# A change to a kernel

A Trainium2 kernel in raw Bass. Each change is traced through the code before it is run; then its result is given, and at the end why.

## The inputs

From the reference program:

~~~python
D_MODEL = 1024
BATCH = 1
SEQ = 256
DEPTH = 1
FOURIER_GROUPS = 4
FOURIER_GROUP_DIM = 128
D_FOURIER = FOURIER_GROUPS * FOURIER_GROUP_DIM
D_CONV = D_MODEL
CONV_WIDTH = 3
N_BRANCHES = 2
D_IN_PROJ = D_FOURIER + 3 * D_CONV + N_BRANCHES * D_MODEL
N_EXPERTS = 16
EC_CAPACITY = 2
D_EXPERT = 2048
N_MOD = 6
RMS_EPS = 1e-6
HEAD_DIM = 64
NSA_HEADS = 8
NSA_KV_GROUPS = 2
NSA_HPG = NSA_HEADS // NSA_KV_GROUPS
NSA_WIDTH = NSA_HEADS * HEAD_DIM
NSA_KV_WIDTH = NSA_KV_GROUPS * HEAD_DIM
CMP_LEN = 32
CMP_STRIDE = 16
CMP_HIDDEN = 2 * HEAD_DIM
SLC_BLOCK = 64
SLC_TOPN = 16
WINDOW = 512
MOBA_HEADS = 8
MOBA_WIDTH = MOBA_HEADS * HEAD_DIM
MOBA_BLOCK = 256
MOBA_TOPK = 3
TOTAL_HEADS = NSA_HEADS + MOBA_HEADS
Q_CHUNK = 32
COL_WIDTHS = (NSA_WIDTH, 6 * NSA_KV_WIDTH, 3 * NSA_HEADS, NSA_WIDTH, 3 * MOBA_WIDTH, MOBA_WIDTH, 2 * D_MODEL)
IN_COLS = NSA_WIDTH + 6 * NSA_KV_WIDTH + 3 * NSA_HEADS + NSA_WIDTH + 3 * MOBA_WIDTH + MOBA_WIDTH + 2 * D_MODEL
DEPTH_3 = 2
def setup_inputs(seed=0):
    out = dict(first_inputs(seed))
    for name, value in second_inputs(seed + 1).items():
        if name != "x":
            out[name + "_2"] = value
    for name, value in third_inputs(seed + 2).items():
        if name != "x":
            out[name + "_3"] = value
    return out
def setup_inputs(seed=0):
    import zlib
    import numpy as np
    out = dict(_drawn_inputs(seed))
    spreads = {}
    factors = {'g_norm_mix': 3.807,
     'b_gate': 8.0,
     'g_norm_moe': 5.534,
     'b_router': 8.0,
     'cmp_pe_k_2': 8.0,
     'na_rpb_3': 6.211,
     'diff_lambda_3': 6.296,
     'diff_subln_3': 2.78,
     'mla_q_norm_3': 8.0,
     'mla_kv_norm_3': 8.0}
    for name, (base, spread) in spreads.items():
        noise = np.random.default_rng([zlib.crc32(name.encode()), seed]).standard_normal(out[name].shape)
        drawn = base * np.exp(spread * noise) if base else spread * noise
        out[name] = __import__('jax').numpy.asarray(drawn.astype(out[name].dtype))
    for name, factor in factors.items():
        out[name] = (out[name] * factor).astype(out[name].dtype)
    return out
~~~

## The kernel

This version passes the check below. Parts that the changes do not touch are left out, as marked.

~~~python
import math
from contextlib import ExitStack
import numpy as np
import concourse.bass as bass
from concourse import mybir
ALU = mybir.AluOpType
ACT = mybir.ActivationFunctionType
AX_X = mybir.AxisListType.X
F32 = mybir.dt.float32
F32R = mybir.dt.float32r
P = 128
T = 256
TT = T // P
D = 1024
# ... lines 15 to 21 left out
RINGM = 6
BIG = 1e30
NHEAD = 16
HD = 64
NCMP = (T - 32) // 16 + 1
# ... lines 27 to 33 stand in the diff
NA_SPAN = T // GRID_W
REL = 2 * T
NAREL = 2 * GRID_W
def t5_bucket(rel):
    nb, exact = 16, 8
    side = np.where(rel > 0, nb, 0)
    n = np.abs(rel)
    q = np.maximum(n, 1).astype(np.float32) / np.float32(exact)
    large = exact + (np.log(q) / np.float32(math.log(1024 / exact)) * np.float32(nb - exact)).astype(np.int32)
    return side + np.where(n < exact, n, np.minimum(large, nb - 1))
def build_constants():
    c = {}
    tok = np.arange(T)
    c["ident"] = np.eye(P)
    c["ones"] = np.ones((P, P))
    q, k = tok[:, None], tok[None, :]
    causal = np.where(q >= k, (q - k).astype(np.float64), BIG)
    c["dist"] = np.concatenate([causal[:P, :P], causal[P:, :]], axis=1)
    end = np.arange(16) * 16 + 31
    dc = np.where((q >= end[None, :]) & (np.arange(16)[None, :] < NCMP), (q - end[None, :]).astype(np.float64), BIG)
    c["cmpdist"] = dc.reshape(TT, P, 16).transpose(1, 0, 2).reshape(P, 32)
    c["cmpvalid"] = (tok >= 31).astype(np.float64).reshape(TT, P).T
    col = np.arange(GRID_W)
    start = np.clip(col - NA_COLS // 2, 0, GRID_W - NA_COLS)
    out = ~((col[None, :] >= start[:, None]) & (col[None, :] < start[:, None] + NA_COLS))
    c["nawin"] = np.tile(np.where(out, BIG, 0.0), (2, NA_SPAN))
    half = 16
    freq = np.float32(10000.0) ** (-np.arange(half, dtype=np.float32) / np.float32(half))
    ang = (tok.astype(np.float32)[:, None] * freq[None, :]).astype(np.float32)
    for n, f in (("cos", np.cos), ("sin", np.sin)):
# ... lines 64 to 69 stand in the diff
    mult = sum(((np.abs(rel) <= w // 2) & (rel % d == 0)).astype(np.int64) for w, d in NDIL)
    add = np.zeros((P, REL))
    add[4:8] = np.where(mult > 0, -np.log(np.maximum(mult, 1)), BIG)
    names = list(c)
    kept = np.concatenate([c[n] for n in names], axis=1).astype(np.float32)
    at, pos = {}, 0
    for n in names:
        at[n] = (pos, c[n].shape[1])
        pos += c[n].shape[1]
    a = 2 * np.pi * (np.outer(tok, tok) % T) / T
    s = 1.0 / math.sqrt(T * P)
    dft_s = np.concatenate([np.cos(a) * s, np.sin(a) * s], axis=1).reshape(TT, P, 2 * T).transpose(1, 0, 2)
    b = 2 * np.pi * (np.outer(np.arange(P), np.arange(P)) % P) / P
    dft = np.concatenate([dft_s.reshape(P, TT * 2 * T), np.cos(b), -np.sin(b)], axis=1).astype(np.float32)
    return kept, at, dft, np.concatenate([hot, add], axis=1).astype(np.float32)
def slope(i):
    return float(np.float32(2.0 ** (-8.0 * (i + 1) / NHEAD)))
# ... lines 87 to 107 left out
AT = {n: i for i, n in enumerate(PIECES)}
# ... lines 109 to 112 left out
LAT = {n: i for i, n in enumerate(LP)}
# ... lines 114 to 137 left out
def parted(n, count):
    return [("part", n, r, count) for r in range(count)] + [("piece", n)]
def woven(pieces, count, jobs):
    out, done, total = [], 0, len(pieces) * count
    for i, n in enumerate(pieces):
        for r in range(count):
            out.append(("part", n, r, count))
            if r == count - 1:
                out.append(("piece", n))
            upto = len(jobs) * (i * count + r + 1) // total
            out += [("job", j) for j in jobs[done:upto]]
            done = upto
    return out
# ... lines 151 to 180 left out
CH2 += [("kc", U2AT["kv"], KT, 512, 0, 256, 0, "kc"), ("ksvs", U2AT["kv"], KT, 512, 256, 256, 0, "vs"),
        ("kw", U2AT["kvwg"], KT, 280, 0, P, 0, "kw"), ("vwg", U2AT["kvwg"], KT, 280, P, P + 24, 0, "vw")]
# ... lines 183 to 189 left out
CH3 += [(n, L3AT[("win1", "win3", "win4", "win5")[i // 2]], KT, 512, 256 * (i % 2), 256, 0, n)
        for i, n in enumerate(("qa0", "ka0", "va0", "qb0", "kb0", "vb0", "qc0", "kc0"))]
CH3 += [("vc0", L3AT["win2"], KT, 256, 0, 256, 0, "vc0")]
CH3 += [(f"wo3_{h}", L3AT[f"wo{h // 2}"], KT, 512, 256 * (h % 2), 256, 0, f"wo3_{h}") for h in range(4)]
CH3 += [(f"gu{i}", L3AT[f"gu{i // 2}"], KT, 512, 256 * (i % 2), 256, 0, f"gu{i}") for i in range(22)]
# ... lines 195 to 207 stand in the diff
    full = []
    for item in plan:
        full.append(item)
        if item[0] == "part" and item[1] in own[1:]:
# ... lines 212 to 219 left out
PLAN2 = with_splits(PLAN2, CH2, None)
PLAN3 = with_splits(PLAN3, CH3, 34)
WOVEN3 = PLAN3.index(("part", "qb0", 0, 8))
def program(nc, a, cst_at, out):
    with ExitStack() as ctx:
        def sb(name, cols, parts=P):
            return ctx.enter_context(nc.sbuf_tensor(name, [parts, cols], F32))[:, :]
        def sem(name):
            return ctx.enter_context(nc.semaphore(name))
        def dram(name, shape):
            return nc.dram_tensor(name, shape, F32, kind="Internal").ap()
        def twice(name, cols):
            with nc.sbuf_tensor(name, [P, cols], F32) as t:
                t = t[:, :]
            return t, ctx.enter_context(nc.sbuf_tensor(name + "_r", [P, cols], F32R))[:, :]
# ... lines 235 to 243 left out
        psum = ctx.enter_context(nc.psum_tensor("psum", [P, 8, 512], F32))[:, :, :]
        def K(name):
            o, n = cst_at[name]
            return cst[:, o:o + n]
        def R(at, kt, c=2):
            return arena_r[:, at:at + c * kt * T].rearrange("p (c k t) -> p c k t", c=c, k=kt)
        ident, ones = K("ident"), K("ones")
        class Place:
            def __init__(self, at):
                self.at = at
            def __call__(self, n):
                self.at += n
                assert self.at <= ARENA, self.at
                return arena[:, self.at - n:self.at]
# ... lines 258 to 311 left out
        top8 = pm(8)
        pp = pm((NE + 1) * 4).rearrange("p (e t c) -> p e t c", e=NE + 1, t=TT)
        cur = pm(4)
        p2 = Place(D)
        zA = p2(D).rearrange("p (t n) -> p t n", t=TT)
# ... lines 317 to 327 stand in the diff
        qbT = p2(4 * T).rearrange("p (k t) -> p k t", k=4)
        vbn = p2(TT * 512).rearrange("p (t n) -> p t n", t=TT)
        zB = p2(TT * 512).rearrange("p (t n) -> p t n", t=TT)
        oA = p2(TT * 512).rearrange("p (t n) -> p t n", t=TT)
        oB = p2(TT * 512).rearrange("p (t n) -> p t n", t=TT)
        mAT = p2(KT * T).rearrange("p (k t) -> p k t", k=KT)
        mBT = p2(KT * T).rearrange("p (k t) -> p k t", k=KT)
        xn3 = mAT.rearrange("p k t -> p (k t)").rearrange("p (t d) -> p t d", t=TT)
        mixn = mBT.rearrange("p k t -> p (k t)").rearrange("p (t d) -> p t d", t=TT)
        ksP = arena[:, 0:4 * T].rearrange("p (f g t) -> p f g t", f=2, g=2)
        kwP = p2(4 * T).rearrange("p (f g t) -> p f g t", f=2, g=2)
        kbP = p2(8 * T).rearrange("p (m f t) -> p m f t", m=4, f=2)
        kcP = p2(64).rearrange("p (f n) -> p f n", f=2)
        yjunk = arena[:, 3 * D:5 * D].rearrange("p (t d) -> p t d", t=TT)
# ... lines 342 to 347 stand in the diff
        q3 = p3(4 * T).rearrange("p (k t) -> p k t", k=4)
        kdP = p3(8 * T).rearrange("p (m f c t) -> p m f c t", m=2, f=2, c=2)
        knP = arena[:, 2 * D:3 * D].rearrange("p (m f t) -> p m f t", m=2, f=2)
        mixR = R(3 * D, KT)
        actR = R(3 * D, FT)
# ... lines 353 to 369 left out
        p3.at = act_end
        t5b = p3(8 * TT * T).rearrange("p (h t n) -> p h t n", h=8, t=TT)
        pj.at = p3.at
# ... lines 373 to 376 left out
        def small(n, _p=[0]):
            _p[0] += n
            assert _p[0] <= 512
            return stat[:, _p[0] - n:_p[0]]
        neghalf = small(2)
        mod = small(48)
        Am, Bm, Af = small(8), small(8), small(8)
        ssq, rstd = small(2), small(2)
        ssq4 = small(8)
        rsum, rrec = small(2), small(2)
        negmax = small(2)
        jmin, jsum, jrec = small(4), small(4), small(4)
        lamneg = small(LAYERS)
        lamsum = small(4)
        lamexp = small(4)
        subg = small(LAYERS * HD).rearrange("p (l n) -> p l n", l=LAYERS)
        hstat = small(16)
        hrstd = small(8)
# ... lines 395 to 400 stand in the diff
        na_rep = dram("na_rep", (LAYERS * 4 * 7, GRID_W * NAREL))
        w_ready = [sem(f"w_ready{i}") for i in range(RING)]
        wm_ready = [sem(f"wm_ready{i}") for i in range(RINGM)]
        w2_ready = [sem(f"w2_ready{i}") for i in range(RING)]
        c_high = [sem(f"c_high{i}") for i in range(3)]
# ... lines 406 to 408 left out
        g_ready = sem("g_ready")
        g_free = [sem(f"g_free{i}") for i in range(4)]
# ... lines 411 to 437 left out
        pad2_set, pad3_set = sem("pad2_set"), sem("pad3_set")
# ... lines 439 to 441 left out
        y_out = sem("y_out")
        merge_done = sem("merge_done")
        act_done = sem("act_done")
        k_s, k_min, k_exp, k_t, k_p, k_o, k_done = (sem(n) for n in ("k_s", "k_min", "k_exp", "k_t", "k_p", "k_o", "k_done"))
# ... lines 446 to 451 stand in the diff
            return ring[:, (n % m) * SLOT:(n % m + 1) * SLOT]
        def chunk(blk, c):
            _, n, kt, width, c0, cols, at, _ = (CH1, CH2, CH3)[blk][c]
            lo = (n % RING) * SLOT + at
            w, low = (t[:, lo:lo + kt * width].rearrange("p (k c) -> p k c", k=kt)[:, :, c0:c0 + cols]
# ... lines 457 to 459 left out
            return w, high, low
# ... lines 461 to 468 left out
        def piece(eng, i, l=None):
            if l is None:
                eng.wait_ge(g_ready, i + 1)
            else:
                eng.wait_ge(g3_ready, l * LPN + (i + 1))
        def bank_free(eng, i, l=None):
            if i >= 4:
                if l is None:
                    eng.wait_ge(g_free[i % 4], i // 4)
                else:
                    eng.wait_ge(g3_free[i % 4], l * BANK3[i % 4] + i // 4)
        def taken(eng, *idx, l=None):
            for i in sorted({i % 4: i for i in sorted(idx)}.values()):
                if l is None:
                    eng.wait_ge(g_free[i % 4], i // 4 + 1)
                else:
                    eng.wait_ge(g3_free[i % 4], l * BANK3[i % 4] + (i // 4 + 1))
        def G(i):
            return psum[:, i % 4, :]
# ... lines 488 to 498 left out
        class Splitter:
# ... lines 500 to 506 left out
            def half(self, c, i):
                self.split(c, i)
                self.next = c + i
        class High(Splitter):
            def split(self, c, i):
# ... lines 512 to 522 left out
                w, high, _ = chunk(blk, c)
                k = halves(blk, c)[i]
                nc.scalar.copy(high[:, k, :], w[:, k, :]).then_inc(c_high[blk], 1)
        class Low(Splitter):
            def split(self, c, i):
                blk, l = self.blk, self.l
                w, high, low = chunk(blk, c)
# ... lines 530 to 532 left out
                nc.vector.tensor_tensor(low[:, k, :], w[:, k, :], high[:, k, :].bitcast(F32),
                                        ALU.subtract).then_inc(c_low[blk], 1)
        def job3(j, l):
            kind, h, c, t = JOBS3[j]
            qs = slice(t * P, t * P + P)
            if kind == "mla":
                return dict(q=qmT[0:96, h, qs], k=kmT[0:96, h, :], widths=[P] * TT, bias=None,
                            v=[vd[:, i, h * HD:h * HD + HD] for i in range(TT)],
                            out=mix[:, t, 768 + h * HD:832 + h * HD], coef=None, first=True)
            b = ("na", "diff", "dil").index(kind)
            kp = kdP[:, h // 2, h % 2, c, :] if kind == "diff" else knP[:, h // 2, h % 2, :]
            bias = nab[:, h, t, :] if kind == "na" else t5b[:, h + 4 * (kind == "dil"), t, :]
            return dict(q=q3[:, 2 * (kind == "diff") + h // 2, qs], k=kp, widths=[P] * TT,
                        bias=bias, v=[v3[:, b, i, h * HD:h * HD + HD] for i in range(TT)],
                        out=mix[:, t, 256 * b + h * HD:256 * b + h * HD + HD],
                        coef=lamneg[:, bass.ds(l, 1)] if c else None, first=c == 0)
        def job2(j):
            br, h, t = JOBS2[j]
            g = h // 4
            qs = slice(t * P, t * P + P)
# ... lines 553 to 562 stand in the diff
                            out=out_, coef=None, first=True)
            kk, vv, i = (ksP, vs, 1) if br == "slc" else (kwP, vw, 2)
            return dict(q=qaT[:, h // 2, qs], k=kk[:, h % 2, g, 0:nk], widths=[P] * (t + 1), dist=dist,
                        slope=slope(2 * h), v=[vv[:, u, g * HD:g * HD + HD] for u in range(t + 1)],
                        out=out_, coef=gn[:, t, 8 * i + h:8 * i + h + 1], first=False)
        block = ctx.enter_context(nc.Block())
        @block.sync
        def _(sp):
            sp.dma_start(cst, a["c_kept"]).then_inc(in_cst, 16)
            def unit(n, *moves):
                if n >= RING:
                    sp.wait_ge(g_ready, LAST[n - RING] + 1)
# ... lines 575 to 583 left out
            def win(i):
# ... lines 585 to 590 left out
            for i in range(11):
                win(i)
                if i == 0:
# ... lines 594 to 600 left out
                    sp.dma_start(gbc, a["g_final"].unsqueeze(0).partition_broadcast(P).squeeze(1)).then_inc(in_moe, 16)
# ... lines 602 to 622 left out
            for i in [(N_MOE + j) % RING for j in range(RING)] + [RING]:
                prev = max(n for n in range(N_MOE) if n % RING == i) if i < RING else N_MOE - 1
                sp.wait_ge(g_ready, LAST[prev] + 1)
# ... lines 626 to 636 left out
            def unit2(name, *moves):
# ... lines 638 to 640 left out
                else:
                    sp.wait_ge(g_ready, LAST2[n - RING] + 1)
# ... lines 643 to 666 left out
            for l in range(LAYERS):
                def unit3(name, *moves):
                    n = L3AT[name]
                    if n < RING and l == 0:
                        prev = max(m for m in LAST2 if m % RING == n)
                        sp.wait_ge(g_ready, LAST2[prev] + 1)
# ... lines 673 to 715 left out
        def _(pool):
# ... lines 717 to 722 left out
            def rstd_of(k):
# ... lines 724 to 727 left out
                nc.gpsimd.tensor_scalar(rstd, ssq, 1.0 / D, EPS, ALU.mult, ALU.add).then_inc(n_ms, 1)
# ... lines 729 to 743 left out
            pool.dma_start(na_rep.rearrange("r (q n) -> r q n", q=GRID_W),
                           na_row.unsqueeze(1).broadcast_to([56, GRID_W, NAREL])).then_inc(rel_na, 16)
            pool.wait_ge(rel_st, 16)
            pool.dma_start(t5_rep[:, 0:P * REL].rearrange("r (q n) -> r q n", q=P),
                           t5_row.unsqueeze(1).broadcast_to([8, P, REL])).then_inc(rel_rep, 16)
            pool.wait_ge(rel_na, 16 * 10)
            rstd_of(1)
            pool.wait_ge(n_xn, 2)
            nc.gpsimd.memset(acc.rearrange("p t d -> p (t d)"), 0.0).then_inc(e_acc, 1)
            pool.wait_ge(e_sel, 1)
# ... lines 754 to 759 stand in the diff
            rstd_of(3)
            def bias_loads(l):
                for h in range(4):
                    for t in range(TT):
# ... lines 764 to 772 left out
            def roots(dst_, src, widths, sq, ms, need, at):
                pool.wait_ge(sq, need)
                for lo, hi, w in widths:
# ... lines 776 to 780 left out
            for l in range(LAYERS):
# ... lines 782 to 790 left out
                roots(hrstd, hstat, [(0, 8, HD)], d_sq, d_ms, l + 1, l + 1).then_inc(d_rstd, 1)
                roots(rstd, ssq, [(0, 2, D)], n3_sq, n3_ms, l * 4 + 4, l * 2 + 2).then_inc(n3_rstd, 1)
            pool.dma_start(gbc, a["final_norm_3"].unsqueeze(0).partition_broadcast(P).squeeze(1)).then_inc(in_fin, 16)
            roots(rstd, ssq, [(0, 2, D)], n3_sq, n3_ms, LAYERS * 4 + 2, LAYERS * 2 + 1).then_inc(n3_rstd, 1)
        @block.scalar
        def _(act):
# ... lines 797 to 821 left out
            def ada_part(u):
# ... lines 823 to 826 left out
                nc.scalar.copy(part[:, p % 2, :], G(i)).then_inc(g_free[i % 4], 1)
            act.wait_ge(v_cols, 1)
            act.wait_ge(consts_set, 2)
            nc.scalar.activation(csil[:, :, 0:1], vec1[:, 64:72].unsqueeze(2), ACT.Silu).then_inc(c_act, 1)
# ... lines 831 to 833 left out
            nc.scalar.activation(lamexp, lamsum, ACT.Exp).then_inc(lam_e, 1)
# ... lines 835 to 838 left out
            for i in (AT["uf0"], AT["uf1"]):
# ... lines 840 to 842 left out
                nc.scalar.copy(uf[:, :, 256 * h:256 * h + 256],
                               G(i).rearrange("p (t n) -> p t n", t=TT)).then_inc(g_free[i % 4], 1)
            for g in range(4):
                i = AT[f"dfta{g}"]
                piece(act, i)
                nc.scalar.copy(Bcs[:, g, :], G(i)).then_inc(g_free[i % 4], 1)
            for nm, dstT in (("v", vT), ("b", bT)):
                for h in range(4):
# ... lines 851 to 853 left out
                    nc.scalar.copy(dstT[:, 2 * h:2 * h + 2, :],
                                   G(i).rearrange("p (k t) -> p k t", k=2)).then_inc(g_free[i % 4], 1)
# ... lines 856 to 861 left out
            for b, (nm, dstT) in enumerate((("ga", gaT), ("gb", gbT))):
                for h in range(4):
# ... lines 864 to 870 left out
                    o.then_inc(g_free[i % 4], 1)
# ... lines 872 to 884 left out
            for h in (1, 3):
# ... lines 886 to 891 left out
                o.then_inc(g_free[i % 4], 1)
# ... lines 893 to 896 left out
            with act.Fori(0, NE) as e:
                act.wait_ge(e_gath, e + 1)
                nc.scalar.copy(xg, psum[:, 3, 0:T]).then_inc(e_xg, 1)
                act.wait_ge(e_unit, e * UPE + 4)
                nc.scalar.activation(sil, psum[:, 0, :], ACT.Silu).then_inc(e_sil, 1)
                act.wait_ge(e_hTp, e + 1)
                nc.scalar.copy(hT.rearrange("p s n -> p (s n)"), psum[:, 3, :]).then_inc(e_hT, 1)
                act.wait_ge(e_unit, e * UPE + UPE)
                nc.scalar.copy(ysb, psum[:, 2, 0:T]).then_inc(e_y, 1)
# ... lines 906 to 911 left out
            def take(name, d, func=ACT.Copy, scale=1.0, src=None, l=None):
                i = AT[name] if l is None else LAT[name]
                piece(act, i, l)
                src = G(i) if src is None else src(G(i))
                free = g_free if l is None else g3_free
                return nc.scalar.activation(d, src, func, scale=scale).then_inc(free[i % 4], 1)
            def two(g):
                return g.rearrange("p (k n) -> p k n", k=2)
            SC = HD ** -0.5
            for h in range(2):
                high.ahead(C2AT[f"qa{h}"])
                take(f"qa{h}", qaT[:, 2 * h:2 * h + 2, :], scale=-SC, src=two)
            high.ahead(C2AT["kc"])
            high.ahead(C2AT["ksvs"])
            take("vs", vs, src=lambda g: two(g[:, 0:2 * P]))
            high.ahead(C2AT["kw"])
            high.ahead(C2AT["vwg"])
            i = AT["vw"]
            piece(act, i)
            nc.scalar.copy(vw, two(G(i)[:, 0:2 * (P + 24)])[:, :, 0:P])
# ... lines 932 to 938 stand in the diff
            i = AT["kcT"]
            piece(act, i)
# ... lines 941 to 947 stand in the diff
                nk = sum(J["widths"])
                nc.scalar.activation(sbuf[:, b, 0:nk], sbuf[:, b, 0:nk], ACT.Exp, bias=jmin[:, b:b + 1], scale=-1.0,
                                     accum_out=jsum[:, b:b + 1]).then_inc(exps, 1)
            def probs_of(j, J, turned, used, probs, base=0, pbuf=pbuf):
                b = j % 2
                act.wait_ge(turned, base + (j + 1))
                if j >= 2:
                    act.wait_ge(used, base + (j - 1))
# ... lines 956 to 962 stand in the diff
                    if n >= 2:
                        probs_of(n - 2, job2(n - 2), j_t, j_o, j_p)
                    exp_of(n, job2(n), j_min, j_exp)
# ... lines 966 to 971 stand in the diff
                    take(n, zB[:, :, 256 * h:256 * h + 256], ACT.Silu, src=two)
                elif n[:2] == "qb":
                    take(n, qbT[:, 2 * h:2 * h + 2, :], scale=-SC, src=two)
                elif n[:2] == "kb":
                    i = AT[n]
                    piece(act, i)
                    for f in range(2):
                        o = nc.scalar.copy(kbP[HD * f:HD * f + HD, 2 * h:2 * h + 2, f, :], two(G(i)[HD * f:HD * f + HD, :]))
                    o.then_inc(g_free[i % 4], 1)
                elif n[:2] == "vb":
                    take(n, vbn[:, :, 256 * h:256 * h + 256], src=two)
                else:
                    take(n, (mAT if n[1] == "A" else mBT)[:, 2 * h:2 * h + 2, :], src=two)
            for j in (NJ2 - 2, NJ2 - 1):
# ... lines 986 to 1076 left out
        def _(pe):
            def mm(o, l, r, s=True, e=True):
                return nc.tensor.matmul(o, l, r, start=s, stop=e)
            def unit(n):
                pe.wait_ge(w_ready[n % RING], landed(n))
            def ready(o, l):
                return o.then_inc(g_ready if l is None else g3_ready, 1)
# ... lines 1084 to 1144 left out
            nc.tensor.transpose(psum[:, 5, 128:206], vrow[0:78, 1, :], ident[0:78, 0:78]).then_inc(v_used, 1)
            pe.wait_ge(in_rel, 48)
            mm(psum[0:8, 7, :], t5tab[0:32, :], t5hot[0:32, :]).then_inc(v_used, 1)
            pe.wait_ge(rel_src, 1)
            pe.wait_ge(c_act, 1)
            def mod_second(u):
# ... lines 1151 to 1155 left out
                else:
# ... lines 1157 to 1159 left out
                    mm(psum[:, 6 + r % 2, :], ones, part[:, ADA_AT[u] % 2, :]).then_inc(mod_mm, 1)
            def mod_first(u):
# ... lines 1162 to 1168 left out
                o.then_inc(g_ready, 1)
# ... lines 1170 to 1183 left out
            for g in range(4):
# ... lines 1185 to 1188 left out
                o.then_inc(g_ready, 1)
            for h in range(2):
# ... lines 1191 to 1197 left out
                o.then_inc(g_ready, 1)
# ... lines 1199 to 1225 left out
            o.then_inc(g_ready, 1)
# ... lines 1227 to 1231 left out
            o.then_inc(g_ready, 1)
# ... lines 1233 to 1237 left out
            o.then_inc(g_ready, 1)
# ... lines 1239 to 1243 left out
            o.then_inc(g_ready, 1)
# ... lines 1245 to 1307 left out
            for c in range(2):
                w = W(U2AT["w1"], 16, P, 2048 * c)
                for l in range(4):
                    for j in range(4):
                        o = mm(G(i)[32 * j:32 * j + 32, c * P:c * P + P], kb2[:, c, 4 * l + j, :], w[:, 4 * l + j, :],
                               l == 0, l == 3)
            o.then_inc(g_ready, 1)
            rows3(AT["za0"], 1, "za0", xs)
            i = AT["hk"]
            bank_free(pe, i)
            taken(pe, AT["hp"])
            for c in range(2):
                o = mm(G(i)[:, 32 * c:32 * c + 32], hkp[:, c * P:c * P + P], K("fold"))
            o.then_inc(g_ready, 1)
            rows3(AT["za1"], 1, "za1", xs)
            taken(pe, AT["hk"])
            i = AT["kcT"]
            bank_free(pe, i)
            w = slot(U2AT["kvwg"])[:, KT * 280:KT * 280 + 3 * HD]
# ... lines 1327 to 1335 stand in the diff
                mm(psum[:, 4 + j % 2, 0:sum(J["widths"])], J["q"], J["k"]).then_inc(s_, 1)
            def turn(j, J, x_, p_, t_, base=0, sbuf=sbuf):
                pe.wait_ge(x_, base + (j + 1))
                if j >= 1:
                    pe.wait_ge(p_, base + j)
                at = 0
                for i, w in enumerate(J["widths"]):
                    c = i * P
                    o = nc.tensor.transpose(psum[0:w, 6, c:c + P], sbuf[:, j % 4, at:at + w], ident)
                    at += w
                o.then_inc(t_, 1)
            def values(j, J, p_, d_, o_, base=0, pbuf=pbuf):
                pe.wait_ge(p_, base + (j + 1))
                if j >= 1:
                    pe.wait_ge(d_, base + j)
                n = len(J["widths"])
                for i, w in enumerate(J["widths"]):
# ... lines 1353 to 1361 stand in the diff
                    if n >= 2:
                        turn(n - 2, job2(n - 2), j_exp, j_p, j_t)
                    if n >= 3:
                        values(n - 3, job2(n - 3), j_p, j_done, j_o)
                    continue
                if kind == "part":
                    r, count = rest
                    (cols3 if n[0] in "mqk" else rows3)(AT[n], 1, n, xs, r=r, count=count)
            for j in (NJ - 2, NJ - 1):
                turn(j, job2(j), j_exp, j_p, j_t)
                values(j - 1, job2(j - 1), j_p, j_done, j_o)
            values(NJ - 1, job2(NJ - 1), j_p, j_done, j_o)
            for h in range(4):
# ... lines 1375 to 1383 left out
                o.then_inc(g_ready, 1)
            for q in range(2):
                for b, nm in ((0, "wa"), (1, "wb")):
                    for h in (2 * q, 2 * q + 1):
                        cols3(AT[f"{nm}{h}"], 1, f"{nm}{h}", (yR[:, 0], yR[:, 1]), k0=4 * b,
                              first=AT[f"yt{2 * b}"] if h == 0 else None)
            for h in range(4):
                rows3(AT[f"wo2_{h}"], 1, f"wo2_{h}", xs, counted=m_done if h == 0 else None)
            with pe.Fori(0, LAYERS) as l:
# ... lines 1393 to 1398 left out
                win = ("qa0", "ka0", "va0", "qb0", "kb0", "vb0", "qc0", "kc0", "vc0", "cq")
                done = set()
                for kind, n, *rest in PLAN3:
                    if kind == "job":
                        br = JOBS3[n][0]
# ... lines 1404 to 1417 left out
                    if n in win:
                        (rows3 if n[0] == "v" or n == "cq" else cols3)(i, 2, n, xs, l, r=r, count=count,
                                                                       first=LAT["n4_0"] if n == "cq" else None)
# ... lines 1421 to 1458 left out
                for h in range(4):
                    rows3(LAT[f"wo3_{h}"], 2, f"wo3_{h}", (mixR[:, 0], mixR[:, 1]), l,
                          first=LAT["mix0"] if h == 0 else None)
# ... lines 1462 to 1481 left out
        def _(dve):
# ... lines 1483 to 1490 left out
            def modulated(first, A, B, l=None, whole=None):
                for h in range(4):
# ... lines 1493 to 1505 left out
                    o.then_inc((g_free if l is None else g3_free)[i % 4], 1)
# ... lines 1507 to 1515 left out
            v.tensor_copy(vec2, psum[:, 5, 128:206]).then_inc(v_cols, 1)
            dve.wait_ge(v_used, 2)
            dve.wait_ge(in_rel, 48)
            v.scalar_tensor_tensor(t5vec[0:8, :], psum[0:8, 7, :], -1.0, diladd[0:8, :], ALU.mult,
                                   ALU.add).then_inc(rel_src, 1)
# ... lines 1521 to 1526 left out
            v.tensor_reduce(lamsum, lamprod.rearrange("p l c n -> p (l c) n"), AX_X, ALU.add).then_inc(lam_s, 1)
# ... lines 1528 to 1534 left out
            def gate_half(r):
                dve.wait_ge(mod_mm, ADA_AT[GATE_UNITS[r]] + 1)
                g = (gate_m, gate_f)[r // 2][:, 512 * (r % 2):512 * (r % 2) + 512]
                v.tensor_tensor(g, psum[:, 6 + r % 2, :], g, ALU.add).then_inc(mod_done, 1)
# ... lines 1539 to 1543 left out
            low = Low(dve, 0)
# ... lines 1545 to 1550 left out
            for h in range(2):
                i = AT[f"dftb{h}"]
                piece(dve, i)
                parts(pair(G(i)), (fmR[:, 0], fmR[:, 1]), slice(2 * h, 2 * h + 2)).then_inc(g_free[i % 4], 1)
# ... lines 1555 to 1560 left out
            for h in range(4):
# ... lines 1562 to 1568 left out
                v.tensor_tensor(cv[:, 2 * h:2 * h + 2, 1:T + 1], pair(G(i)), vT[:, 2 * h:2 * h + 2, :],
                                ALU.mult).then_inc(g_free[i % 4], 1)
# ... lines 1571 to 1594 left out
            for nm, gate in (("wf", gaT), ("wc", gbT)):
                for h in range(4):
# ... lines 1597 to 1602 left out
                    v.tensor_tensor(g, pair(G(i)), g, ALU.mult).then_inc(g_free[i % 4], 1)
# ... lines 1604 to 1610 left out
            for h in range(4):
# ... lines 1612 to 1616 left out
                v.tensor_tensor(mt, G(i).rearrange("p (t n) -> p t n", t=TT),
                                gate_m[:, c].unsqueeze(1).broadcast_to([P, TT, 256]), ALU.mult).then_inc(g_free[i % 4], 1)
                v.drain()
                v.tensor_tensor(x[:, :, c], x[:, :, c], mt, ALU.add).then_inc(x1_done, 1)
            dve.wait_ge(x1_sq, 4)
            v.tensor_reduce(ssq, ssq4.rearrange("p (t h) -> p t h", t=TT), AX_X, ALU.add).then_inc(x1_red, 1)
            normed(1, xn2)
            for h in (0, 2):
# ... lines 1625 to 1630 left out
                o.then_inc(g_free[i % 4], 1)
            i = AT["rt"]
            piece(dve, i)
            v.tensor_copy(lgp, G(i)[:, 0:T]).then_inc(g_free[i % 4], 1)
# ... lines 1635 to 1637 left out
            v.tensor_tensor(lg, G(i)[:, 0:TT * NE].rearrange("p (t e) -> p t e", t=TT),
                            brow.unsqueeze(1).broadcast_to([P, TT, NE]), ALU.add).then_inc(g_free[i % 4], 1)
            v.drain()
            v.tensor_reduce(negmax, lg, AX_X, ALU.max, negate=True).then_inc(r_lg, 1)
# ... lines 1642 to 1650 left out
            v.tensor_copy(work[0:NE, :], G(i)[0:NE, 0:T]).then_inc(g_free[i % 4], 1)
# ... lines 1652 to 1661 left out
            v.scalar_tensor_tensor(cnt[0:NE, :], mk[0:NE, :], -1000.0, cnt[0:NE, :], ALU.mult, ALU.add).then_inc(r_sel, 1)
# ... lines 1663 to 1666 left out
            v.tensor_copy(pp[:, 0:NE, :, 0], G(i)[:, 0:TT * NE].rearrange("p (t e) -> p e t", t=TT)).then_inc(g_free[i % 4], 1)
# ... lines 1668 to 1677 left out
            with dve.Fori(0, NE) as e:
# ... lines 1679 to 1685 left out
                v.tensor_tensor(xeT.rearrange("p (j c) n -> p j c n", j=4), xs_e, per_k[1], ALU.add).then_inc(e_xe, 1)
                dve.wait_ge(e_selTp, e + 1)
                v.tensor_copy(selT, psum[:, 2, 0:T]).then_inc(e_selT, 1)
# ... lines 1689 to 1691 left out
                v.tensor_tensor(gu, sil, psum[:, 1, :], ALU.mult).then_inc(e_gu, 1)
# ... lines 1693 to 1698 left out
            for t in range(TT):
                v.tensor_tensor(acc[:, t, :], acc[:, t, :], gate_f, ALU.mult)
                v.drain()
                v.tensor_tensor(x[:, t, :], x[:, t, :], acc[:, t, :], ALU.add).then_inc(x2_done, 1)
            low = Low(dve, 1)
# ... lines 1704 to 1714 left out
            def doubled(name, d):
# ... lines 1716 to 1720 left out
                o.then_inc(g_free[i % 4], 1)
# ... lines 1722 to 1727 left out
            o.then_inc(g_free[i % 4], 1)
            v.memset(kb2.rearrange("p c l n -> p (c l) n")[:, :, 2 * NCMP:32], 0.0)
            v.drain()
            for c in range(2):
                for g in range(2):
                    for u in range(2):
                        src = k2[:, c, g, 16 * u:16 * u + 16 * NCMP].rearrange("p (n r o) -> p r n o", r=8, o=2)[:, :, :, 0]
                        d = kb2[:, c, 8 * u:8 * u + 8, g * NCMP:g * NCMP + NCMP]
                        pe_ = vec2[:, 46 + 16 * c + 8 * u:54 + 16 * c + 8 * u].unsqueeze(2).broadcast_to([P, 8, NCMP])
                        o = v.tensor_tensor(d, src, pe_, ALU.add)
            o.then_inc(kb_done, 1)
            dve.wait_ge(pad2_set, 4)
            doubled("ks", ksP)
            low.ahead(C2AT["ksvs"])
            doubled("kw", kwP)
            low.ahead(C2AT["kw"])
            low.ahead(C2AT["vwg"])
            i = AT["hp"]
            piece(dve, i)
            v.tensor_copy(hkp, G(i)[:, 0:2 * P]).then_inc(g_free[i % 4], 1)
            low.ahead(C2AT["za0"])
            low.ahead(C2AT["za1"])
# ... lines 1750 to 1756 stand in the diff
                scored = psum[:, 4 + j % 2, 0:nk]
                dve.wait_ge(s_, base + (j + 1))
                if j >= 4:
                    dve.wait_ge(t_, base + (j - 3))
                if "dist" in J:
                    v.scalar_tensor_tensor(sbuf[:, b, 0:nk], J["dist"], J["slope"], scored, ALU.mult, ALU.add)
                    v.drain()
                    v.tensor_reduce(jmin[:, b:b + 1], sbuf[:, b, 0:nk], AX_X, ALU.min).then_inc(m_, 1)
                elif J["bias"] is None:
                    v.tensor_copy(sbuf[:, b, 0:nk], scored)
                    v.tensor_reduce(jmin[:, b:b + 1], scored, AX_X, ALU.min).then_inc(m_, 1)
                else:
                    v.memset(spare[:, j:j + 1], 0.0)
                    v.tensor_tensor_reduce(sbuf[:, b, 0:nk], scored, J["bias"], 1.0, 3e38,
                                           ALU.add, ALU.min, jmin[:, b:b + 1]).then_inc(m_, 1)
            def finish(j, J, x_, o_, d_, base=0):
                b = j % 4
                dve.wait_ge(x_, base + (j + 1))
                v.reciprocal(jrec[:, b:b + 1], jsum[:, b:b + 1])
                v.drain()
                if J["coef"] is not None:
                    v.tensor_tensor(jrec[:, b:b + 1], jrec[:, b:b + 1], J["coef"], ALU.mult)
                    v.drain()
                dve.wait_ge(o_, base + (j + 1))
                if J["first"]:
                    v.tensor_scalar(J["out"], psum[:, 7, 0:HD], jrec[:, b:b + 1], None, ALU.mult).then_inc(d_, 1)
                else:
# ... lines 1784 to 1790 stand in the diff
                        finish(n - 3, job2(n - 3), j_exp, j_o, j_done)
                    if n == len(NSA_JOBS) + 4:
                        v.drain()
                        taken(dve, AT["za0"], AT["za1"])
# ... lines 1795 to 1800 stand in the diff
                low.half(*behind.pop(0))
            for j in range(NJ2 - 3, NJ2):
                finish(j, job2(j), j_exp, j_o, j_done)
            v.drain()
            taken(dve, AT["zb0"], AT["zb1"])
            v.tensor_tensor(oB, oB, zB, ALU.mult).then_inc(y_done, 1)
            for h in range(4):
                i = AT[f"yt{h}"]
                piece(dve, i)
                parts(pair(G(i)), (yR[:, 0], yR[:, 1]), slice(2 * h, 2 * h + 2)).then_inc(g_free[i % 4], 1)
            low.ahead(C2AT["mB3"])
            for q in range(2):
                for nm, gate in (("wa", mAT), ("wb", mBT)):
                    for h in (2 * q, 2 * q + 1):
# ... lines 1815 to 1819 left out
                        v.tensor_tensor(g, pair(G(i)), g, ALU.mult).then_inc(g_free[i % 4], 1)
# ... lines 1821 to 1834 left out
            v.tensor_tensor(x, x, mixn, ALU.add).then_inc(x4_done, 1)
# ... lines 1836 to 1842 left out
            def head_squares():
# ... lines 1844 to 1846 left out
                v.tensor_reduce(hstat[:, 0:8], hsq.rearrange("p t h n -> p (t h) n"), AX_X, ALU.add).then_inc(d_sq, 1)
# ... lines 1848 to 1856 left out
            with dve.Fori(0, LAYERS) as l:
# ... lines 1858 to 1869 left out
                low = Low(dve, 2, l)
# ... lines 1871 to 1874 left out
                behind = []
                for at, (kind, n, *_) in enumerate(PLAN3):
# ... lines 1877 to 1915 left out
                    elif n == "uq1":
# ... lines 1917 to 1924 left out
                        v.tensor_tensor(x2, rp[:, 2, :, :, :], rp[:, 3, :, :, :], ALU.add).then_inc(rope_q, 1)
                    elif n == "ukv1":
# ... lines 1927 to 1931 left out
                        wide = [rk[:, c, :, :].unsqueeze(2).broadcast_to([P, TT, 4, 16]) for c in range(4)]
                        v.tensor_tensor(kcat[:, :, :, 64:80], wide[0], wide[1], ALU.subtract)
                        v.tensor_tensor(kcat[:, :, :, 80:96], wide[2], wide[3], ALU.add).then_inc(rope_k, 1)
# ... lines 1935 to 1943 left out
                for h in range(4):
# ... lines 1945 to 1947 left out
                    v.tensor_tensor(x[:, :, c], G(i).rearrange("p (t n) -> p t n", t=TT), x[:, :, c],
                                    ALU.add).then_inc(g3_free[i % 4], 1)
# ... lines 1950 to 1966 left out
                for q in range(4):
# ... lines 1968 to 1970 left out
                    v.tensor_tensor(xs, G(i), xs, ALU.add).then_inc(g3_free[i % 4], 1)
# ... lines 1972 to 1989 left out
    arrays.update(c_kept=kept, c_dft=dft, c_rel=rel)
# ... lines 1991 to 1996 left out
~~~

## The check

Each version is built for the chip and then run in the instruction-level simulator with its race detector on. The run must end, and the outputs must be finite and agree with the reference within bounds. A version can fail by a data race, a semaphore race, a deadlock, NaN or inf, wrong values, a read of memory that it has not written, or a refusal by the build. The simulator fills memory that was never written with NaN and refuses most reads of bytes that still belong to an earlier tile. The race detector takes semaphore waits and drains, with what follows from them, as order. Queue order serves between TensorE's matmuls and transposes, except in the row-tile case below; on another engine it does not order a compute instruction's write after an earlier compute instruction's read, whatever the distance. It also counts as data races, when nothing orders them, two engines on one PSUM bank and 32-partition quadrant, reads included; two matmuls from different row tiles of one tiling mode into one bank and quadrant; and two Pool instructions in which different Q7 cores both read or both write the same 16 partitions, the cores being counted from each operand's start partition. A wait on an engine's compute instruction covers its earlier compute instructions. Most reads of SBUF or PSUM bytes last written under another tensor's name are refused, padding included.

## Change 1, to the kernel above

~~~diff
--- before.py
+++ after.py
@@ -27,7 +27,7 @@
 DFF = ((8 * D + 3 * 256 - 1) // (3 * 256)) * 256
 FT = DFF // P
 LAYERS = 2
-ARENA = 21624
+ARENA = 21616
 GATE_UNITS = (4, 5, 10, 11)
 NDIL = ((128, 1), (512, 4), (2048, 16))
 GRID_W, NA_ROWS, NA_COLS = 64, 8, 16
@@ -64,6 +64,7 @@
         c[n] = f(ang.astype(np.float64)).reshape(TT, P, half).transpose(1, 0, 2).reshape(P, TT * half)
     c["slots"] = np.tile(np.arange(CAP) - 999.0, (P, 4))
     c["fold"] = (np.arange(P)[:, None] % 32 == np.arange(32)[None, :]).astype(np.float64)
+    c["pick"] = (np.arange(P)[:, None] // 16 == np.arange(8)[None, :]).astype(np.float64)
     rel = np.arange(REL) - (T - 1)
     hot = np.zeros((P, REL))
     hot[t5_bucket(rel), np.arange(REL)] = 1.0
@@ -195,13 +196,14 @@
 CH3 += [(f"dn{i}", L3AT[f"dn{i // 2}"], 2, D, 0, D, 2 * D * (i % 2), f"dn{i}") for i in range(11)]
 assert len(CH3) % 2 == 0
 C1AT, C2AT, C3AT = ({c[0]: i for i, c in enumerate(ch)} for ch in (CH1, CH2, CH3))
-NSA_JOBS = [(br, h, t) for h in range(8) for br in ("cmp", "slc", "win") for t in range(TT)]
+NSA_JOBS = [(br, h, t) for h in range(8) for br in ("slc", "win") for t in range(TT)]
 MOBA_JOBS = [("moba", h, t) for h in range(8) for t in range(TT)]
 JOBS2 = NSA_JOBS + MOBA_JOBS
 _tail = (names("qb", 2) + names("kb", 2) + names("vb", 2) + names("zb", 2) + names("mA", 4)
          + names("mB", 4))
 NJ2 = len(JOBS2)
-PLAN2 = woven(_tail, 4, range(NJ2))
+PLAN2 = ([("wide", "scores", t) for t in range(TT)] + parted("qb0", 4) + [("wide", "turn", t) for t in range(TT)]
+         + parted("qb1", 4) + [("wide", "values", t) for t in range(TT)] + woven(_tail[2:], 4, range(NJ2)))
 def with_splits(plan, chunks, after):
     last = {c[7]: i for i, c in enumerate(chunks)}
     own = [item[1] for item in plan if item[0] == "piece" and item[1] in last]
@@ -317,11 +319,16 @@
         p2.at = 3 * D
         qaT = p2(4 * T).rearrange("p (k t) -> p k t", k=4)
         yR = R(3 * D, KT)
+        wide = Place(p2.at)
         k2 = p2(2 * 2 * T).rearrange("p (c g t) -> p c g t", c=2, g=2)
+        vwide = wide(8 * HD).rearrange("p (h n) -> p h n", h=8)
+        swide = wide(TT * 8 * 16).rearrange("p (t h n) -> p t h n", t=TT, h=8)
+        pwide = wide(TT * P).rearrange("p (t n) -> p t n", t=TT)
+        assert wide.at <= p2.at
         kb2 = p2(2 * 16 * 32).rearrange("p (c l n) -> p c l n", c=2, l=16)
         hkp = mt2[:, 0:2 * P]
         hk = p2(64).rearrange("p (c n) -> p c n", c=2)
-        vcn = p2(2 * HD).rearrange("p (g n) -> p g n", g=2)
+        hkw = p2(2 * HD).rearrange("p (h n) -> p h n", h=8)
         vs = p2(TT * P).rearrange("p (t n) -> p t n", t=TT)
         vw = p2(TT * P).rearrange("p (t n) -> p t n", t=TT)
         gn = p2(TT * 24).rearrange("p (t n) -> p t n", t=TT)
@@ -342,6 +349,7 @@
         pj = Place(p2.at)
         sbuf = pj(4 * T).rearrange("p (b n) -> p b n", b=4)
         pbuf = pj(2 * T).rearrange("p (b n) -> p b n", b=2)
+        bwide = pj(TT * 8 * 16).rearrange("p (t h n) -> p t h n", t=TT, h=8)
         p3 = Place(0)
         nab = p3(8 * T).rearrange("p (h t n) -> p h t n", h=4, t=TT)
         p3.at = 3 * D
@@ -395,6 +403,7 @@
         halfs = small(8)
         subl = small(HD)
         spare = small(NJ3)
+        wmin, wrec = (small(TT * 8).rearrange("p (t h) -> p t h", t=TT) for _ in range(2))
         t5_row = dram("t5_row", (8, REL))
         t5_rep = dram("t5_rep", (8, (P + 1) * REL))
         na_row = dram("na_row", (LAYERS * 4 * 7, NAREL))
@@ -446,6 +455,8 @@
         in_post = sem("in_post")
         kb_done, gn_done, m_done, y_done, x4_done = (sem(n) for n in ("kb_done", "gn_done", "m_done", "y_done", "x4_done"))
         j_s, j_min, j_exp, j_t, j_p, j_o, j_done = (sem(n) for n in ("j_s", "j_min", "j_exp", "j_t", "j_p", "j_o", "j_done"))
+        q_bias, q_s, q_min, q_exp, q_norm, q_t, q_p, q_o, q_done = (
+            sem(n) for n in ("q_bias", "q_s", "q_min", "q_exp", "q_norm", "q_t", "q_p", "q_o", "q_done"))
         s_out = sem("s_out")
         rel_src = sem("rel_src")
         def slot(n, m=RING):
@@ -553,10 +564,6 @@
             out_ = (oB if br == "moba" else oA)[:, t, h * HD:h * HD + HD]
             dist = K("dist")[:, 0:P] if t == 0 else K("dist")[:, P:P + T]
             nk = P * (t + 1)
-            if br == "cmp":
-                return dict(q=qaT[:, h // 2, qs], k=kcP[:, h % 2, g * NCMP:(g + 1) * NCMP], widths=[NCMP],
-                            dist=K("cmpdist")[:, 16 * t:16 * t + NCMP], slope=slope(2 * h),
-                            v=[vcn[0:NCMP, g, :]], out=out_, coef=gn[:, t, h:h + 1], first=True)
             if br == "moba":
                 return dict(q=qbT[:, h // 2, qs], k=kbP[:, h // 2, h % 2, 0:nk], widths=[P] * (t + 1), dist=dist,
                             slope=slope(2 * h + 1), v=[vbn[:, i, h * HD:h * HD + HD] for i in range(t + 1)],
@@ -754,6 +761,12 @@
             for pad in (arena[:, 0:4 * T], kwP.rearrange("p f g t -> p (f g t)"), kbP.rearrange("p m f t -> p (m f t)"),
                         kcP.rearrange("p f n -> p (f n)")):
                 nc.gpsimd.memset(pad, 0.0).then_inc(pad2_set, 1)
+            nc.gpsimd.memset(hkw.rearrange("p h n -> p (h n)"), 0.0).then_inc(pad2_set, 1)
+            for t in range(TT):
+                for h in range(8):
+                    o = nc.gpsimd.tensor_scalar(bwide[:, t, h, 0:NCMP], K("cmpdist")[:, 16 * t:16 * t + NCMP],
+                                                slope(2 * h), None, ALU.mult)
+            o.then_inc(q_bias, 1)
             rstd_of(2)
             pool.wait_ge(x3_done, TT)
             pool.dma_start(gbc, a["norm_post_2"].partition_broadcast(P).squeeze(1)).then_inc(in_post, 16)
@@ -932,7 +945,15 @@
             take("vw", gn, ACT.Sigmoid, src=lambda g: two(g[:, 0:2 * (P + 24)])[:, :, P:P + 24])
             high.ahead(C2AT["za0"])
             take("za0", zA[:, :, 0:256], ACT.Silu, src=two)
-            take("hk", hk[:, :, 0:2 * NCMP], ACT.Silu, src=lambda g: two(g[:, 0:64])[:, :, 0:2 * NCMP])
+            act.wait_ge(pad2_set, 5)
+            i = AT["hk"]
+            piece(act, i)
+            nc.scalar.activation(hk[:, 0, 0:2 * NCMP], G(i)[:, 0:2 * NCMP], ACT.Silu)
+            for g in range(2):
+                o = nc.scalar.activation(hkw[:, 4 * g:4 * g + 4, 0:NCMP],
+                                         G(i)[:, 32 + g * NCMP:32 + (g + 1) * NCMP].unsqueeze(1).broadcast_to([P, 4, NCMP]),
+                                         ACT.Silu)
+            o.then_inc(g_free[i % 4], 1)
             high.ahead(C2AT["za1"])
             take("za1", zA[:, :, 256:512], ACT.Silu, src=two)
             act.wait_ge(pad2_set, 4)
@@ -941,7 +962,6 @@
             for f in range(2):
                 o = nc.scalar.copy(kcP[HD * f:HD * f + HD, f, 0:2 * NCMP], G(i)[HD * f:HD * f + HD, 0:2 * NCMP])
             o.then_inc(g_free[i % 4], 1)
-            take("vcn", vcn[0:NCMP, :, :], src=lambda g: two(g[0:NCMP, 0:2 * HD]))
             def exp_of(j, J, mins, exps, base=0, sbuf=sbuf):
                 b = j % 4
                 act.wait_ge(mins, base + (j + 1))
@@ -956,7 +976,7 @@
                 w = J["widths"]
                 d = pbuf[0:w[0], b, 0:len(w) * P]
                 nc.scalar.copy(d, psum[0:w[0], 6, 0:len(w) * P]).then_inc(probs, 1)
-            for kind, n, *_ in PLAN2:
+            for kind, n, *rest in PLAN2:
                 if kind == "part":
                     continue
                 if kind == "job":
@@ -966,6 +986,16 @@
                     continue
                 if kind == "split":
                     high.half(*n)
+                    continue
+                if kind == "wide":
+                    t = rest[0]
+                    if n == "scores":
+                        act.wait_ge(q_min, t + 1)
+                        nc.scalar.activation(swide[:, t, :, 0:NCMP], swide[:, t, :, 0:NCMP], ACT.Exp,
+                                             scale=-1.0).then_inc(q_exp, 1)
+                    elif n == "turn":
+                        act.wait_ge(q_t, t + 1)
+                        nc.scalar.copy(pwide[:, t, :], psum[:, 6, t * P:t * P + P]).then_inc(q_p, 1)
                     continue
                 h = int(n[-1])
                 if n[:2] == "zb":
@@ -1327,9 +1357,7 @@
             mm(G(i)[:, 0:2 * NCMP], w[:, 0:P], hk[:, 0, 0:2 * NCMP]).then_inc(g_ready, 1)
             i = AT["vcn"]
             bank_free(pe, i)
-            for g in range(2):
-                o = mm(G(i)[0:NCMP, g * HD:g * HD + HD], hk[:, 1, g * NCMP:g * NCMP + NCMP], w[:, P:P + HD])
-            o.then_inc(g_ready, 1)
+            mm(G(i)[:, 0:HD], hkw.rearrange("p h n -> p (h n)"), w[:, P:P + HD]).then_inc(g_ready, 1)
             def scores(j, J, s_, m_, base=0):
                 if j >= 2:
                     pe.wait_ge(m_, base + (j - 1))
@@ -1353,9 +1381,29 @@
                     o = mm(psum[:, 7, 0:HD], pbuf[0:w, j % 2, i * P:i * P + P], J["v"][i], i == 0, i == n - 1)
                 o.then_inc(o_, 1)
             NJ = len(JOBS2)
-            taken(pe, *[AT[n] for n in ("qa0", "qa1", "ks", "kw", "vs", "vw", "kcT", "vcn")])
+            taken(pe, *[AT[n] for n in ("qa0", "qa1", "kcT")])
             for kind, n, *rest in PLAN2:
+                if kind == "wide":
+                    t = rest[0]
+                    if n == "scores":
+                        for m in range(4):
+                            s_ = psum[:, 4 + t, 32 * m:32 * m + 32].rearrange("p (f n) -> p f n", f=2)[:, :, 0:NCMP]
+                            g = m // 2
+                            o = mm(s_, qaT[:, m, t * P:t * P + P], kcP[:, :, g * NCMP:(g + 1) * NCMP])
+                        o.then_inc(q_s, 1)
+                    elif n == "turn":
+                        pe.wait_ge(q_norm, t + 1)
+                        nc.tensor.transpose(psum[:, 6, t * P:t * P + P], swide[:, t, :, :].rearrange("p h n -> p (h n)"),
+                                            ident).then_inc(q_t, 1)
+                    else:
+                        pe.wait_ge(q_p, TT)
+                        taken(pe, AT["vcn"])
+                        mm(psum[:, 7 - t, :], pwide[:, t, :], vwide.rearrange("p h n -> p (h n)")).then_inc(q_o, 1)
+                    continue
                 if kind == "job":
+                    if n == 0:
+                        taken(pe, *[AT[m] for m in ("ks", "kw", "vs", "vw")])
+                        pe.wait_ge(q_done, TT)
                     if n == len(NSA_JOBS):
                         taken(pe, *[AT[m] for m in ("qb0", "qb1", "kb0", "kb1", "vb0", "vb1")])
                     scores(n, job2(n), j_s, j_min)
@@ -1750,7 +1798,34 @@
             taken(dve, AT["vw"])
             for t in range(TT):
                 o = v.tensor_scalar(gn[:, t, 0:8], gn[:, t, 0:8], K("cmpvalid")[:, t:t + 1], None, ALU.mult)
+            v.memset(swide.rearrange("p t h n -> p (t h) n")[:, :, NCMP:16], 0.0)
+            dve.wait_ge(q_bias, 1)
+            i = AT["vcn"]
+            piece(dve, i)
+            v.tensor_tensor(vwide, G(i)[:, 0:HD].unsqueeze(1).broadcast_to([P, 8, HD]),
+                            K("pick").unsqueeze(2).broadcast_to([P, 8, HD]), ALU.mult).then_inc(g_free[i % 4], 1)
             v.drain()
+            def per_head(ap, t):
+                return ap[:, t, :].unsqueeze(2).broadcast_to([P, 8, NCMP])
+            def wide_least(t):
+                d = swide[:, t, :, 0:NCMP]
+                dve.wait_ge(q_s, t + 1)
+                s_ = psum[:, 4 + t, 0:P].rearrange("p (h n) -> p h n", h=8)[:, :, 0:NCMP]
+                v.tensor_tensor(d, s_, bwide[:, t, :, 0:NCMP], ALU.add)
+                v.drain()
+                v.tensor_reduce(wmin[:, t, :], d, AX_X, ALU.min)
+                v.drain()
+                v.tensor_tensor(d, d, per_head(wmin, t), ALU.subtract).then_inc(q_min, 1)
+            def wide_norm(t):
+                d = swide[:, t, :, 0:NCMP]
+                dve.wait_ge(q_exp, t + 1)
+                v.tensor_reduce(wrec[:, t, :], d, AX_X, ALU.add)
+                v.drain()
+                v.reciprocal(wrec[:, t, :], wrec[:, t, :])
+                v.drain()
+                v.tensor_tensor(wrec[:, t, :], wrec[:, t, :], gn[:, t, 0:8], ALU.mult)
+                v.drain()
+                v.tensor_tensor(d, d, per_head(wrec, t), ALU.mult).then_inc(q_norm, 1)
             def least(j, J, s_, t_, m_, base=0, sbuf=sbuf):
                 b = j % 4
                 nk = sum(J["widths"])
@@ -1784,7 +1859,7 @@
                     v.scalar_tensor_tensor(J["out"], psum[:, 7, 0:HD], jrec[:, b:b + 1], J["out"],
                                            ALU.mult, ALU.add).then_inc(d_, 1)
             behind = []
-            for kind, n, *_ in PLAN2:
+            for kind, n, *rest in PLAN2:
                 if kind == "job":
                     least(n, job2(n), j_s, j_t, j_min)
                     if n >= 3:
@@ -1795,6 +1870,16 @@
                         v.tensor_tensor(oA, oA, zA, ALU.mult).then_inc(y_done, 1)
                     if behind:
                         low.half(*behind.pop(0))
+                elif kind == "wide":
+                    if n == "scores":
+                        wide_least(rest[0])
+                    elif n == "turn":
+                        wide_norm(rest[0])
+                    else:
+                        while behind:
+                            low.half(*behind.pop(0))
+                        dve.wait_ge(q_o, rest[0] + 1)
+                        v.tensor_copy(oA[:, rest[0], :], psum[:, 7 - rest[0], :]).then_inc(q_done, 1)
                 elif kind == "split":
                     behind.append(n)
             while behind:
~~~

### Trace

1. Hunks in order.
- `ARENA` 21624 to 21616.
- New constant `pick` [128, 8].
- `NSA_JOBS` loses "cmp": 32 jobs. `PLAN2` gains "wide" scores, turn and values items around `qb0` and `qb1`.
- Arena: `vwide` (512), `swide` (256), `pwide` (256) laid over `k2` (1024); `vcn` replaced by `hkw` [8, 16], the same 128 columns.
- `bwide` (256 columns) after `pbuf`.
- `wmin`, `wrec`: 16 columns each of `stat`.
- Nine semaphores `q_*`.
- `job2` loses the cmp branch.
- Pool: memset of `hkw` (`pad2_set` to 5), 16 `tensor_scalar` into `bwide`, `q_bias`.
- ACT: `hk` and `hkw` Silu; `take("vcn")` removed; Exp on `swide`; copy of bank 6 into `pwide`.
- PE: one `vcn` matmul; shorter `taken`; wide scores into bank 4+t, transposes into bank 6, values into bank 7-t; waits at job 0.
- DVE: pad memset, `vwide`, `wide_least`, `wide_norm`, copy into `oA`.

2. Layout. Scores: column `32*m + 16*f + n`, head h = 2m+f, so column 16h+n, as the DVE view `(h n)` with h=8 reads it. Group `m // 2` equals `h // 4` for m=0..3. The removed job used `qaT[:, h // 2]` and `kcP[:, h % 2]`; both agree. `hkw` column 16h+n becomes output partition 16h+n of the `vcn` piece; `pick` keeps partition p for head p//16. The values matmul gives [128, 512], one bank, column 64h+d, matching `oA[:, t, h*HD:...]`. NCMP = 224//16+1 = 15. `vwide`+`swide`+`pwide` = 1024, so the assert holds.

3. Padding. Column 15 of `swide` is set by the DVE memset, followed by `v.drain()`; the transpose waits on `q_norm`, a later DVE increment. Column 15 of `hkw` is zeroed by Pool, ACT waits `pad2_set` 5, so partitions 16h+15 of `vwide` are 0. Column 15 of `bwide` and of the PSUM scores is never read. No NaN enters here. Fully masked rows: `d - wmin` has a 0 in every row, so the sum is at least 1, and `cmpvalid` zeroes `gn` before the drain.

4. Reuse of `k2`. Its last printed readers are the DVE adds into `kb2`. The memset of `swide` and the write of `vwide` come later on DVE. Is there more than queue order? `piece(dve, AT["hp"])` waits on a PE piece that reads `kb2`; the PE wait on `kb_done` lies in lines left out. With it the write follows the read. ACT writes `pwide` after `q_t`, which follows `q_norm`: ordered.

5. `hkw` matmul. PE runs `taken(pe, AT["hk"])` before `kcT` and `vcn`; the increment sits on the last `hkw` activation and covers the earlier ones. `bank_free` counts for `vcn` are unchanged: one increment, now by DVE. DVE has no `taken` of `vcn` to wait on in the printed lines; PE takes it before values.

6. `bwide` and the Pool memset of `hkw`. Both are written after `pool.wait_ge(e_sel, 1)`, beside pad memsets of neighbouring regions. `hkw` lies among `p2` buffers; `bwide` beyond `pbuf`. Which MoE buffers (`pm`) share those columns is in lines left out. All Pool operands start at partition 0, so each core keeps its 16 partitions.

7. Banks 4 and 5. PE writes bank 4 (t=0, `q_s`=1), bank 5 (t=1, `q_s`=2). DVE reads bank 4 after `q_s`>=1 while PE writes bank 5: different banks. Jobs 0 and 1 overwrite them after `q_done`>=2, a DVE increment later than `wide_least`. The four matmuls per bank all have start set and do not accumulate; by the Trainium skill, PSUM page, the flag clears bits and not data, so earlier columns survive. The strided output [128, 2, 15] with step 16 matches the moving operand [128, 2, 15] of `kcP`.

8. Bank 6 in "turn". The plan holds the two items back to back: `("wide","turn",0)`, `("wide","turn",1)`. PE:
`pe.wait_ge(q_norm, t + 1)`, `transpose(psum[:, 6, t * P:t * P + P], ...).then_inc(q_t, 1)`.
ACT: `act.wait_ge(q_t, t + 1)`, `copy(pwide[:, t, :], psum[:, 6, t * P:t * P + P]).then_inc(q_p, 1)`.
Trip t=0: PE waits `q_norm`>=1, writes bank 6 columns 0:128, `q_t`=1. ACT waits `q_t`>=1, reads columns 0:128, all 128 partitions, `q_p`=1.
Trip t=1: PE waits only `q_norm`>=2, writes bank 6 columns 128:256, all partitions.
Does `q_norm`>=2 imply that the ACT copy of t=0 is done? `wide_norm(1)` waits `q_exp`>=2. On ACT both Exp activations belong to the "scores" items, ahead of the `qb0` take and of the copy of t=0. So `q_exp`=2 says nothing of that copy. Nothing stands on DVE between `wide_norm(0)` and `wide_norm(1)`, the items being adjacent; inserted splits follow "part" items only. Nothing stands on PE between the two transposes. The first `q_p` wait on PE is `pe.wait_ge(q_p, TT)` in "values", after the `qb1` parts.
In the other direction, the copy of t=0 waits `q_t`>=1 only, which the second transpose does not produce. The ACT item before it, the take of `qb0`, waits for a PE piece earlier than both transposes.
The existing `turn` closes this very case with `pe.wait_ge(p_, base + j)`; the wide turn has no such line. The Trainium skill, PSUM page, states that a different address in the same bank and quadrant still collides. The check counts two engines on one bank and quadrant as a data race. The ACT read of columns 0:128 and the PE write of columns 128:256 are unordered on all four quadrants.

9. Values. PE waits `q_p`>=2, so both copies are done before t=1 overwrites bank 6 whole; t=0 writes bank 7. DVE reads bank 7 after `q_o`>=1 while PE writes bank 6: separate banks. Job turns and values follow `q_done`>=2. `oA` is first written by these copies; `finish` with `first=False` reads it after `j_o`, which follows `q_done` through PE. Closed.

10. Deadlock. `q_s`, `q_min`, `q_exp`, `q_norm`, `q_t`, `q_p`, `q_o`, `q_done` each reach 2 and follow plan order on every engine. `while behind` drains the low splits before DVE blocks on `q_o`. The `qb1` parts on PE come before values, and the drain precedes the `q_o` wait, so PE can proceed. Whether every half reaches PE in time rests on `with_splits`, partly left out; any stall there would come after the turn items.

11. Space. `stat` grows by 32 while `spare` is unchanged; its total cannot be formed. `ARENA` shrinks by 8 columns as `cst` grows by 8; the `Place` totals are left out. Nine more semaphores against the 256 on the core, of which some are reserved; the count cannot be formed.

12. Weighing. Layout, padding, banks 4, 5 and 7 and the counts close. The missing order of step 8 is structural: no wait links the second transpose with the ACT copy of the first, on any schedule. It is met before the `qb1` parts and the values. The forecast is a data race on PSUM bank 6, TensorE write against ScalarE read.

Verdict before the run: it fails with a data race (chance of passing: 5 in 100).

### Result

The version failed with a data race.

~~~text
PsumBankConflict: PSUM bank conflict (core 0): Activation READ(psum) and the earlier PE WRITE(psum) both use PSUM bank 6, partitions 0-31, and nothing orders them: the earlier instruction is PE instruction #4659 and engine Activation is only synchronized with PE instructions through #4658.
Prior Instruction I-4718 :  PE Matmult wait:S[q_norm]>=2 out=[dt.float32@psum_set+3200:[[4096, 128], [1, 128]]] in=[dt.float32@cst_set:[[1162, 128], [1, 128]], dt.float32@arena_set+4736:[[21616, 128], [1, 128]]] start_tensor_calc=True stop_tensor_calc=True is_transpose=True tile_size=(128, 128) tile_position=(0, 0)  update:S[q_t]++1
Current Instruction I-968 : ACT TensorCopy wait:S[q_t]>=1 out=[dt.float32@arena_set+4864:[[21616, 128], [1, 128]]] in=[dt.float32@psum_set+3072:[[4096, 128], [1, 128]]]  update:S[q_p]++1
~~~

## Trying a fix

Step 8 found this fault. PE I-4718, which waits `q_norm`>=2, writes bank 6 at column 128; ACT I-968 reads that bank from column 0 after `q_t`>=1. The second transpose lacks a wait for `q_p`>=1, the count that the first copy into `pwide` posts.

~~~diff
--- before.py
+++ after.py
@@ -1394,4 +1394,6 @@
                     elif n == "turn":
                         pe.wait_ge(q_norm, t + 1)
+                        if t >= 1:
+                            pe.wait_ge(q_p, t)
                         nc.tensor.transpose(psum[:, 6, t * P:t * P + P], swide[:, t, :, :].rearrange("p h n -> p (h n)"),
                                             ident).then_inc(q_t, 1)
~~~

The second transpose now follows the first ACT copy, and the second copy follows that transpose through `q_t`>=2, so bank 6 has one user at a time. The first copy needs only `q_t`>=1 and the take of `qb0`, both earlier on PE, so no wait cycle arises there. No count or space changes. The remaining risk is behind this fault: deferred low splits with 48 jobs woven over 56 parts, or wrong values in the wide path. Chance of passing: 86 in 100.

The patched version passed the check.

The pass confirms that nothing but the missing wait on the first ScalarE copy stood against this version in the check; the patched version was not run on a chip. The wait cures the fault with one edge and keeps the whole change. It gives up the overlap of the second wide transpose with that copy. The risks named in the forecast, deadlock over deferred splits and wrong values, did not appear. The printed job `turn` needs no mend.

## Why change 1 failed

The rule is in the check's statement and in the Trainium skill, "PSUM — Partial Sum Buffer": two engines on one bank and quadrant collide even at disjoint columns. Before the change bank 6 was protected here by `pe.wait_ge(p_, base + j)` in the job `turn`. By that page, an overlap on a chip raises `PSUM_COLLISION` and the reader mostly gets wrong data (not run).

The trace in hindsight. Step 8 decided it and held. Steps 4 (the `kb_done` wait), 6 (MoE buffers under `hkw` and `bwide`), 10 (`with_splits`) and 11 (space and semaphore totals) rested on left-out lines; the message bears out the pair that step 8 led to. The failing version was built, which settles step 11. The patched version adds a single wait in the turn, so its pass settles steps 4, 6 and 10 for the check. The trace named no second fault, and none showed.

To carry over. When a new stage lets TensorE write successive results into different columns of one PSUM bank while another engine copies out the earlier one, check that each later write is ordered after that copy, directly or through other waits, or goes to another bank or to other quadrants; disjoint columns in one bank and quadrant do not separate them.
